# A change to a kernel

A Trainium2 kernel in Tile. Each change is traced through the code before it is run; then its result is given, and at the end why.

## The inputs

From the reference program:

~~~python
D_MODEL = 1024
BATCH = 1
SEQ = 256
DEPTH = 1
N_MEM = 256
EPS = 1e-6
NEG = -1e30
A_HEADS = 16
A_HEAD_DIM = 64
A_WIDTH = A_HEADS * A_HEAD_DIM
MOBA_BLOCK = 256
MOBA_TOPK = 3
MOBA_Q_CHUNK = 32
ROPE_THETA = 10000.0
B_HEADS = 8
B_KEY_DIM = 128
B_VAL_DIM = D_MODEL // B_HEADS
B_KEY_WIDTH = B_HEADS * B_KEY_DIM
B_VAL_WIDTH = B_HEADS * B_VAL_DIM
HGRN_CHUNK = 64
X_HEADS = 4
X_HEAD_DIM = D_MODEL // X_HEADS
FFN_HIDDEN = ((8 * D_MODEL + 3 * 256 - 1) // (3 * 256)) * 256
IN_WIDTHS = (A_WIDTH, A_WIDTH, A_WIDTH, B_KEY_WIDTH, B_KEY_WIDTH, B_VAL_WIDTH, B_VAL_WIDTH, D_MODEL, D_MODEL)
IN_WIDTH = A_WIDTH * 3 + B_KEY_WIDTH * 2 + B_VAL_WIDTH * 2 + D_MODEL * 2
kernel_name = "hybrid_moba_hgrn2_griffin_merge"
_drawn_inputs = setup_inputs
def setup_inputs(seed: int = 0) -> dict:
    key = jax.random.key(seed)
    ks = jax.random.split(key, 24)
    f32 = jnp.float32
    def w(k, shape, fan_in):
        return jax.random.normal(k, shape, f32) * (fan_in ** -0.5)
    def gain(k, shape):
        return 1.0 + 0.02 * jax.random.normal(k, shape, f32)
    x = jax.random.normal(ks[0], (BATCH, SEQ, D_MODEL), f32)
    mem = jax.random.normal(ks[1], (BATCH, N_MEM, D_MODEL), f32)
    offs = jax.random.randint(ks[2], (BATCH, 1), 0, 1024, dtype=jnp.int32)
    positions = offs + jnp.arange(SEQ, dtype=jnp.int32)[None, :]
    return {
        "x": x,
        "mem": mem,
        "positions": positions,
        "norm_mix_g": gain(ks[3], (DEPTH, D_MODEL)),
        "w_in": w(ks[4], (DEPTH, D_MODEL, IN_WIDTH), D_MODEL),
        "hgrn_lb_logits": 0.5 * jax.random.normal(ks[5], (DEPTH + 1, B_KEY_WIDTH), f32),
        "hgrn_norm_g": gain(ks[6], (DEPTH, B_VAL_WIDTH)),
        "w_br_attn": w(ks[7], (DEPTH, A_WIDTH, D_MODEL), A_WIDTH),
        "w_br_hgrn": w(ks[8], (DEPTH, B_VAL_WIDTH, D_MODEL), B_VAL_WIDTH),
        "w_out": w(ks[9], (DEPTH, D_MODEL, D_MODEL), D_MODEL),
        "norm_x_g": gain(ks[10], (DEPTH, D_MODEL)),
        "norm_mem_g": gain(ks[11], (DEPTH, D_MODEL)),
        "wq_x": w(ks[12], (DEPTH, D_MODEL, D_MODEL), D_MODEL),
        "wkv_x": w(ks[13], (DEPTH, D_MODEL, 2 * D_MODEL), D_MODEL),
        "wo_x": w(ks[14], (DEPTH, D_MODEL, D_MODEL), D_MODEL),
        "norm_ffn_g": gain(ks[15], (DEPTH, D_MODEL)),
        "w_ffn_in": w(ks[16], (DEPTH, D_MODEL, 2 * FFN_HIDDEN), D_MODEL),
        "w_ffn_out": w(ks[17], (DEPTH, FFN_HIDDEN, D_MODEL), FFN_HIDDEN),
        "final_norm_g": gain(ks[18], (D_MODEL,)),
    }
def setup_inputs(seed=0):
    import zlib
    import numpy as np
    out = dict(_drawn_inputs(seed))
    spreads = {}
    factors = {'norm_mix_g': 5.455,
     'hgrn_lb_logits': 2.782,
     'hgrn_norm_g': 7.919,
     'norm_x_g': 8.0,
     'norm_mem_g': 8.0,
     'norm_ffn_g': 17.293,
     'final_norm_g': 8.442}
    for name, (base, spread) in spreads.items():
        noise = np.random.default_rng([zlib.crc32(name.encode()), seed]).standard_normal(out[name].shape)
        drawn = base * np.exp(spread * noise) if base else spread * noise
        out[name] = __import__('jax').numpy.asarray(drawn.astype(out[name].dtype))
    for name, factor in factors.items():
        out[name] = (out[name] * factor).astype(out[name].dtype)
    return out
~~~

## The kernel

This version passes the check below. Parts that the changes do not touch are left out, as marked.

~~~python
import itertools
from contextlib import ExitStack
import numpy as np
import concourse.bass as bass
import concourse.bacc as bacc
import concourse.tile as tile
from concourse import mybir
from concourse.bass_utils import run_bass_kernel_spmd
F32 = mybir.dt.float32
F32R = mybir.dt.float32r
I32 = mybir.dt.int32
AF = mybir.ActivationFunctionType
ALU = mybir.AluOpType
AX = mybir.AxisListType
PSUM = bass.MemoryType.PSUM
S, D, NK = 256, 1024, 8
AH, HD = 16, 64
BH = 8
XH, XD = 4, 256
FH = 2816
NF = FH // 128
EPS = 1e-6
NEG = -1e30
LEAD = 2
TOKENS = ((0, 1), (1, 2), (2, 4), (4, 8))
WARM = 15
PIECES = (4, 2, 2)
D1, D2, D3, D4 = 6434.0, -0.01824188232421875, -3.5660341382026672e-06, 2.549093241608853e-10
C1, C2, C3 = 6.28125, 0.0019354820251464844, -1.748455600074497e-07
TWO_PI = 6.283185307179586
RND = 12582912.0
C_ID, C_MA, C_IF = 0, 128, 512
C_W = 544
# ... lines 34 to 36 left out
    def tgroup(name, base):
        return [("T", name, base + c * 512, kh) for c in range(2) for kh in range(2)]
# ... lines 39 to 56 left out
ORDER = plan()
SEVEN = ("P1", "P2", "P6", "P7", "P5", "P3", "P4")
def ffn_plan():
    def seven(q, **after):
        out = []
        for p in SEVEN:
            out.append(("P", q, p))
            out += [("O", o) for o in after.get(p, ())]
        return out
# ... lines 66 to 72 left out
FFN_PLAN = ffn_plan()
DOUBLES = (1, 3, 5, 7, 9)
PINNED = (5, 6)
FIRST = [0, 4, 1, 2, 3]
SPACING = 9
TURNS = {6: (0,), 10: (1,), 12: (2,), 19: (3,), 21: (4,), 28: (5,), 30: (6,), 38: (7,), 41: (8,)}
MIDWAY = {45: (9,)}
def lay(ws):
    out = np.empty((len(ORDER), 128, 2048), np.float32)
    for i, u in enumerate(ORDER):
# ... lines 83 to 85 left out
        elif u[0] == "T":
            w = ws[u[1]][u[3] * 512:(u[3] + 1) * 512, u[2]:u[2] + 512]
            if i < 3:
                n = PIECES[i]
                out[i].reshape(n, 128, 4 // n, 512)[...] = w.reshape(n, 4 // n, 128, 512).transpose(0, 2, 1, 3)
            else:
                out[i].reshape(128, 4, 512)[...] = w.reshape(4, 128, 512).transpose(1, 0, 2)
        elif u[0] == "I":
            o = out[i].reshape(128, 4, 512)
            for m in range(2):
                w = ws["w_ffn_in"][u[2] * 512:(u[2] + 1) * 512, m * FH + u[1] * 256:m * FH + (u[1] + 1) * 256]
                o[:, :, m * 256:(m + 1) * 256] = w.reshape(4, 128, 256).transpose(1, 0, 2)
        else:
            w = ws["w_ffn_out"][u[1] * 256:(u[1] + 1) * 256]
            out[i].reshape(128, 2, 1024)[...] = w.reshape(2, 128, 1024).transpose(1, 0, 2)
# ... lines 101 to 115 left out
def bc(ap, n, axis):
    shape = list(ap.shape)
    shape.insert(axis, n)
    return ap.unsqueeze(axis).to_broadcast(shape)
def build(tc, A, out):
    nc = tc.nc
    V, SC, G, PE, SY = nc.vector, nc.scalar, nc.gpsimd, nc.tensor, nc.sync
    with ExitStack() as ctx:
        def pool(name, bufs, **k):
            return ctx.enter_context(tc.tile_pool(name=name, bufs=bufs, **k))
# ... lines 126 to 133 left out
        def big(tag, name, shape=(128, 8, 256), dt=F32):
            return bp.tile(list(shape), dt, name=name, tag=tag)
        def t2(name, shape=(128, 512)):
            return ta.tile(list(shape), F32, name=name, tag="ta")
        def t2b(name, shape=(128, 512)):
            return tb.tile(list(shape), F32, name=name, tag="tb")
        def small(name, shape):
            return sp.tile([128] + list(shape), F32, name=name)
        def piece(ap, a):
            flat = ap.rearrange("p c -> (p c)")
            return flat[128 * a.start:128 * a.stop].rearrange("(p c) -> p c", p=128)
        def bank(name, shape=(128, 512)):
            return sm.tile(list(shape), F32, name=name, tag="sm")
        cst = cp.tile([128, C_IF], F32, name="cst")
        gv = cp.tile([128, 90], F32, name="gv")
        lm = cp.tile([128, 448], I32, name="lm")
        ifq, posi = gv[:, 56:88], gv[:, 88:90].bitcast(I32)
        nhalf = cp.tile([128, 4], F32, name="nhalf")
        ident = cst[:, C_ID:C_ID + 128]
        H = big("B0", "H", (128, 2, 1024))
        ones = cp.tile([128, 1], F32, name="ones")
        V.memset(nhalf, -0.5)
        V.memset(ones, 1.0)
        ready = {}
        made, at = [0], [0]
        def prep(tags=None, raw=None):
# ... lines 160 to 162 left out
            if raw is None:
                raw = wr.tile([128, 2048], F32, name="raw", tag="raw")
            if tags is None:
                hi = wh.tile([128, 2048], F32R, name="hi", tag="hi")
                lo = wl.tile([128, 2048], F32R, name="lo", tag="lo")
            else:
                hi = big(tags[0], "hix", (128, 2048), F32R)
                lo = big(tags[1], "lox", (128, 2048), F32R)
            pieces = 4 if first else 2
            n = 2048 // pieces
            sent = PIECES[i] if i < len(PIECES) else 1
            for c in range(sent if 0 < i < len(PIECES) else 0):
                a = slice(c * 2048 // sent, (c + 1) * 2048 // sent)
                SY.dma_start(raw[:, a], piece(A["w"][i], a))
# ... lines 177 to 186 left out
        def run(g):
            for _ in g:
                pass
        def nxt(lead=LEAD):
            i = at[0]
            at[0] += 1
            while made[0] <= min(i + lead, len(ORDER) - 1):
                run(prep())
            return ready.pop(i)
        bg, later = [], []
        def tick():
            todo = list(later)
            later.clear()
            for f in todo:
                f()
            for g in list(bg):
                if next(g, 0) == 0:
                    bg.remove(g)
        def start(g):
            bg.append(g)
        def drain(g):
            if g in bg:
                bg.remove(g)
            run(g)
        def mm3(ps, lh, ll, rh, rl, first, last):
            PE.matmul(ps, lh, rh, start=first, stop=False)
            PE.matmul(ps, lh, rl, start=False, stop=False)
            PE.matmul(ps, ll, rh, start=False, stop=last)
        def mm3t(ps, xh, xl, h, l, first, last):
            PE.matmul(ps, xh, h, start=first, stop=False)
            PE.matmul(ps, xh, l, start=False, stop=False)
            PE.matmul(ps, xl, h, start=False, stop=last)
        def by_k(w, k):
            return tuple(t.rearrange("p (k c) -> p k c", k=k) for t in w)
        def halves(dst, ps):
            u = t2("ku", (128, 256))
            SC.activation(u, ps[:, 1], AF.Copy)
            V.tensor_tensor(dst, ps[:, 0], u, op=ALU.add)
        def gemm_f(X2, evict):
            w = by_k(nxt(), 8)
            for m in range(2):
                a = slice(m * 128, (m + 1) * 128)
                ps = mm.tile([128, 2, 256], F32, name="psf", tag="mm")
                for k in range(8):
                    PE.matmul(ps, w[0][:, k, a], X2[:, :, k], start=k == 0, stop=False)
                    PE.matmul(ps[:, 0], w[1][:, k, a], X2[:, 0, k], start=False, stop=k == 7)
                evict(m, ps)
            tick()
        def t_part(ps, w, X, t, kh):
            a = slice(t * 128, (t + 1) * 128)
            for k in range(4):
                kk = kh * 4 + k
                mm3t(ps, X[0][:, kk, a], X[1][:, kk, a], w[0][:, k], w[1][:, k], kk == 0, kk == 7)
        def gemm_t(X, evict, between=()):
            between = list(between)
            pss = [mm.tile([128, 512], F32, name="pst", tag="mm") for _ in range(2)]
            for kh in range(2):
                w = by_k(nxt(), 4)
                for t in range(2):
                    t_part(pss[t], w, X, t, kh)
                    if between:
                        between.pop(0)()
                    if kh == 1:
                        evict(t, pss[t])
                tick()
        def split(src, hi, lo, scale=None):
            if scale is None:
                SC.activation(hi, src, AF.Copy)
                V.tensor_tensor(lo, src, hi.bitcast(F32), op=ALU.subtract)
            else:
                SC.activation(hi, src, AF.Copy, scale=scale)
                V.scalar_tensor_tensor(lo, src, scale, hi.bitcast(F32), op0=ALU.mult, op1=ALU.subtract)
        def rstd_of(ssq, name, n=2, mult=1.0 / D, eps=EPS):
            v = small("v_", [n])
            V.tensor_scalar(v, ssq, mult, eps, op0=ALU.mult, op1=ALU.add)
            r = cp.tile([128, n], F32, name="r_" + name)
            G.tensor_tensor(r, v, nhalf[:, :n], op=ALU.pow)
            return r
        def rows_of(r, name, tag):
            b = bank("rb")
            for t in range(2):
                PE.transpose(b[:, t * 128:(t + 1) * 128], r[:, t:t + 1].to_broadcast([128, 128]), ident)
            o = cp.tile([128, 256], F32, name="rows_" + name, tag=tag)
            SC.activation(o, b[:, :256], AF.Copy)
            return o
        def square(raw, c):
            a = slice(2 * c, 2 * c + 2)
            SC.activation(raw[:, a], raw[:, a], AF.Square)
            if c % 2 == 1:
                b = slice(2 * c - 2, 2 * c)
                V.tensor_tensor(raw[:, a], raw[:, a], raw[:, b], op=ALU.add)
        def feature_sum(raw):
            V.tensor_tensor(raw[:, 2:4], raw[:, 2:4], raw[:, 6:8], op=ALU.add)
            V.tensor_tensor(raw[:, 2], raw[:, 2], raw[:, 3], op=ALU.add)
        def feature_rstd(raw, name):
            ps = bank("ssq", (128, 2))
            for t in range(2):
                PE.matmul(ps[:, t:t + 1], raw[:, 2, t * 128:(t + 1) * 128], ones, start=True, stop=True)
            return rstd_of(ps, name)
        XX = big("P2", "XX", (128, 2, 8, 256), F32R)
        Xh, Xl = XX[:, 0], XX[:, 1]
        X = (Xh, Xl)
# ... lines 289 to 291 left out
        zero, still = t2b("zero", (128, 256)), tb.tile([128, 256], F32R, name="still", tag="tb")
# ... lines 293 to 298 left out
        def part_x(k):
            g1, xk = x0g[:, 256 + k:257 + k], xraw[:, k] if k else x0g[:, 0:256]
            if k:
                SC.activation(Xh[:, k], xk, AF.Copy, scale=g1)
            else:
                V.tensor_scalar(Xh[:, k], xk, g1, None, op0=ALU.mult)
            V.scalar_tensor_tensor(Xl[:, k], xk, g1, Xh[:, k].bitcast(F32), op0=ALU.mult, op1=ALU.subtract)
        def take_x(eng, a, b):
            eng.dma_start(xraw[:, a:b].rearrange("p k c -> p (k c)"), piece(A["xT"], slice(256 * a, 256 * b)))
        warm_act = cp.tile([128, 1], F32, name="warm_act")
# ... lines 309 to 321 left out
        Ct = cp.tile([128, 2, 64], F32, name="Ct")
        St = cp.tile([128, 2, 64], F32, name="St")
        def rope_tables():
            posf = small("posf", [2])
            G.tensor_copy(posf, posi)
            q = cp.tile([128, 7, 2, 32], F32, name="rt")
# ... lines 328 to 330 left out
            def rnd(o, src, c):
                G.tensor_scalar(o, src, c, None, op0=ALU.mult)
                G.tensor_scalar(o, o, RND, None, op0=ALU.add)
                G.tensor_scalar(o, o, RND, None, op0=ALU.subtract)
            def acc(o, a, c, b):
                G.tensor_scalar(u, a, float(c), None, op0=ALU.mult)
                G.tensor_tensor(o, u, b, op=ALU.add)
# ... lines 338 to 367 left out
            for i in range(2):
                rs = r_x[:, i:i + 1]
                for c in range(2):
                    G.tensor_scalar(Ct[:, i, c * 32:(c + 1) * 32], mh[:, i], rs, None, op0=ALU.mult)
                G.tensor_scalar(St[:, i, 0:32], m[:, i], rs, -1.0, op0=ALU.mult, op1=ALU.mult)
                G.tensor_scalar(St[:, i, 32:64], m[:, i], rs, None, op0=ALU.mult)
        rt = rope_tables()
        region = tc.manual_schedule(engines={mybir.EngineType.Pool})
# ... lines 376 to 378 left out
        lbt = cp.tile([128, 8], F32, name="lbt")
        oml = cp.tile([128, 8], F32, name="oml")
        l0, l1 = gv[:, V_L0:V_L0 + 8], gv[:, V_L1:V_L1 + 8]
        lx, le = (cp.tile([128, n], F32, name=z) for z, n in (("lx", 8), ("le", 16)))
        V.tensor_tensor(lx, l0, l1, op=ALU.max)
# ... lines 384 to 391 left out
        QK = big("P0", "QK", (128, 2, 16, 128))
        QP, KS = QK[:, 0], QK[:, 1]
        QQ = big("B6", "QQ", (128, 16, 192))
        gate_a = cp.tile([128, 8], F32, name="gate_a")
        gate_b = cp.tile([128, 8], F32, name="gate_b")
        V.tensor_scalar(gate_a, oml, 0.5, None, op0=ALU.mult)
        V.tensor_tensor(gate_b, lbt, gate_a, op=ALU.add)
        v4 = "p h (a b) -> p (h a) b"
        def turned(th, c, use):
            def turn():
                for b in range(2):
                    bk = bank("fT_", (128, 2, 256))
                    for j in range(2):
                        for t in range(2):
                            PE.transpose(bk[:, j, t * 128:(t + 1) * 128],
                                         th[t][:, (2 * b + j) * 128:(2 * b + j + 1) * 128], ident)
                    use(4 * c + 2 * b, bk)
            later.append(lambda: later.append(turn))
        def ev_f(c):
            th = {}
            def use(h0, bk):
                for j in range(2):
                    h = h0 + j
                    dst = fT[:, 2 * h:2 * h + 2].rearrange("p a b -> p (a b)")
                    if j == 0:
                        SC.activation(dst, bk[:, j], AF.Identity, scale=gate_a[:, h:h + 1], bias=gate_b[:, h:h + 1])
                    else:
                        V.tensor_scalar(dst, bk[:, j], gate_a[:, h:h + 1], gate_b[:, h:h + 1],
                                        op0=ALU.mult, op1=ALU.add)
                a = slice(2 * h0, 2 * h0 + 4)
                SC.activation(KS[:, a], fT[:, a], AF.Copy, scale=-1.0, bias=1.0)
            def ev(t, ps):
                th[t] = t2("fth")
                SC.activation(th[t], ps, AF.Tanh, scale=r_half[:, t:t + 1])
                if t == 1:
                    turned(th, c, use)
            return ev
        def ev_q(c):
            def ev(m, ps):
                a = slice(4 * c + 2 * m, 4 * c + 2 * m + 2)
                u = t2b("qu", (128, 256))
                halves(u, ps)
                V.tensor_tensor(u, u, rows_x, op=ALU.mult)
                q = QQ[:, a, 64:192]
                SC.activation(q, u.rearrange("p (a b) -> p a b", a=2), AF.Silu)
                V.tensor_tensor(QP[:, a], q, fT[:, a], op=ALU.mult)
                odd = QP[:, a].rearrange("p a (b c) -> p a b c", c=2)[:, :, :, 1]
                SC.activation(QQ[:, a, 0:64], odd, AF.Copy)
            return ev
# ... lines 441 to 448 left out
        pss = [[mm.tile([128, 512], F32, name="psg", tag="mm") for _ in range(2)] for _ in range(2)]
# ... lines 450 to 465 left out
        for t in range(2):
            SC.activation(junk[:, t], H[:, t], AF.Square, accum_out=ssqx[:, t:t + 1])
        r_x = rstd_of(ssqx, "x")
        next(rt)
        next(rt)
        r_half = cp.tile([128, 2], F32, name="r_half")
        V.tensor_scalar(r_half, r_x, 0.5, None, op0=ALU.mult)
# ... lines 473 to 483 left out
        ATS = big("P1", "ATS", (128, 40, 128))
        AT = ATS[:, 0:24]
# ... lines 486 to 488 left out
        def blocks(t3, L):
            v = t3.rearrange("p a (i w j) -> p a i w j", w=2, j=L)
            return v[:, :, :, 0, :], v[:, :, :, 1, :]
        def tview(L, g):
            if L == 1:
                return fT[:, 8 * g:8 * g + 8]
            off = {2: 0, 4: 1024, 8: 1536, 16: 1792, 32: 1920, 64: 1984}[L]
            n = 2048 // L
            v = Tt[:, off:off + n].rearrange("p (a b) -> p a b", a=16)
            return v[:, 8 * g:8 * g + 8]
        def level_one(g, bs):
            for b in bs:
                a0 = 8 * g + 2 * b
                ps = bank("l1", (128, 2, 192))
                for j in range(2):
                    PE.matmul(ps[:, j], KS[:, a0 + j], QQ[:, a0 + j], start=True, stop=True)
                V.tensor_tensor(at3[:, a0:a0 + 2], ps[:, :, 64:192], bc(ident, 2, 1), op=ALU.mult)
                _, up = blocks(at3[:, a0:a0 + 2], 1)
                V.copy_predicated(up[:, :, :, 0], bc(lm[:, 0:64], 2, 1), ps[:, :, 0:64])
        def widen(g, L, parts="qkt"):
# ... lines 509 to 511 left out
            if L < 64:
# ... lines 513 to 519 left out
                if "t" in parts:
                    G.tensor_tensor(tview(2 * L, g), T0, Tq, op=ALU.mult)
            else:
                v = "p (h t) b -> p h t b"
                Tf = tview(64, g).rearrange(v, t=2)
# ... lines 525 to 528 left out
        def pair_queries(g, L):
            ga = slice(8 * g, 8 * g + 8)
            n = 32 // L
            mv = [QQ[:, ga, 64 * i:64 * i + 64] for i in range(3)]
            SC.activation(mv[0].rearrange("p a (i j) -> p a i j", j=L), blocks(QP[:, ga], L)[1], AF.Copy)
            widen(g, L, "qt")
            wide = blocks(QP[:, ga], 2 * L)[1]
            SC.activation(mv[1].rearrange("p a (i j) -> p a i j", j=2 * L), wide, AF.Copy)
            near = tview(L, g).rearrange("p a (i w) -> p a i w", w=4)[:, :, :, 1]
            V.tensor_tensor(mv[2].rearrange("p a (i j) -> p a i j", j=2 * L), wide,
                            near.unsqueeze(3).to_broadcast([128, 8, n, 2 * L]), op=ALU.mult)
        def pair_levels(g, L, bs):
            for b in bs:
                a0 = 8 * g + 2 * b
                ps = bank("lp", (128, 2, 192))
                for j in range(2):
                    PE.matmul(ps[:, j], KS[:, a0 + j], QQ[:, a0 + j], start=True, stop=True)
                for i in range(3):
                    M = L if i == 0 else 2 * L
                    li = (1 if L == 2 else 4) + i
                    mask = lm[:, 64 * li:64 * li + 64].rearrange("p (i j) -> p i j", j=M)
                    V.copy_predicated(blocks(at3[:, a0:a0 + 2], M)[1], bc(mask, 2, 1),
                                      ps[:, :, 64 * i:64 * i + 64].rearrange("p a (i j) -> p a i j", j=M))
        def level(g, M):
# ... lines 553 to 563 left out
            elif M == 64:
# ... lines 565 to 568 left out
                V.tensor_copy(at3[0:64, ga, 64:128], ps[0:64])
            else:
                ps = bank("lv", (128, 4, 128))
                for j in range(4):
# ... lines 573 to 600 left out
        def hgrn_out(obh, obl):
            for g in range(2):
                for t in range(2):
                    ps = bank("ho", (128, 4, 128))
                    for j in range(4):
                        h = 4 * g + j
                        a = slice(h * 128, (h + 1) * 128)
                        if t == 0:
                            PE.matmul(ps[:, j], AT[:, 2 * h], Vb[:, 0, a], start=True, stop=True)
                        else:
                            PE.matmul(ps[:, j], AT[:, 16 + h], Vb[:, 0, a], start=True, stop=False)
                            PE.matmul(ps[:, j], AT[:, 2 * h + 1], Vb[:, 1, a], start=False, stop=True)
                    on = t2b("hon", (128, 4, 128))
                    SC.activation(on, ps, AF.Copy)
                    sq = t2("hsq", (128, 4, 128))
# ... lines 616 to 618 left out
                    V.tensor_scalar(v, ssq, 1.0 / 128.0, 128.0 * EPS, op0=ALU.mult, op1=ALU.add)
                    G.tensor_tensor(r, v, nhalf, op=ALU.pow)
                    a = slice(g * 512, (g + 1) * 512)
                    sg = sog[:, t, a].rearrange("p (a b) -> p a b", b=128)
# ... lines 623 to 637 left out
        def block(q, name):
            i, kh = {"11": (1, 0), "21": (1, 1), "12": (0, 0), "22": (0, 1)}[name]
            return A["w"][where["I", q + i, kh]]
        def block_sums():
            def add(t, q, name):
                tc.keep_in_program_order(G.dma_start(t, block(q, name), accum_op=ALU.add, max_dma_last_dim=8192))
            steps = {}
            def at_step(i, f):
                steps.setdefault(i, []).append(f)
            for g, q in enumerate(DOUBLES):
                t1, t2_, t3 = (dr.tile([128, 2048], F32, name="%s_%d" % (z, q)) for z in ("t1", "t2", "t3"))
# ... lines 649 to 656 left out
                if g == 0:
                    t4 = dr.tile([128, 2048], F32, name="t4")
# ... lines 659 to 674 left out
        def ev_v(dst, c, r):
            def ev(t, ps):
                SC.activation(dst[:, t, c * 512:(c + 1) * 512], ps, AF.Copy, scale=r[:, t:t + 1])
            return ev
# ... lines 679 to 687 left out
        def ev_rope(dst, c):
            def ev(t, ps):
                a = t2("ra")
                b = t2b("rb_")
                p3, a3, b3 = (z.rearrange("p (h d) -> p h d", d=64) for z in (ps, a, b))
                V.tensor_tensor(a3, p3, bc(Ct[:, t], 8, 1), op=ALU.mult)
# ... lines 694 to 696 left out
                def turn():
                    bk = bank("rT", (128, 4, 128))
                    for j in range(4):
                        PE.transpose(bk[:, j], a[:, j * 128:(j + 1) * 128], ident)
                    SC.activation(dst[:, 4 * c:4 * c + 4, t * 128:(t + 1) * 128], bk, AF.Copy)
# ... lines 702 to 708 left out
        def duo(hp):
# ... lines 710 to 715 left out
            for ps in ss:
                p = t2("ap", (128, 384))
                mx, nm, sums = small("amx", [2]), small("anm", [2]), small("asum", [2])
                for i, (u, w) in enumerate(parts):
                    V.tensor_tensor_reduce(out=p[:, u:w], in0=ps[:, u:w], in1=cst[:, C_MA + u:C_MA + w],
                                           op0=ALU.add, op1=ALU.max, scale=1.0, scalar=-3e38,
                                           accum_out=mx[:, i:i + 1])
                V.tensor_scalar(nm, mx, -0.125, None, op0=ALU.mult)
                for i, (u, w) in enumerate(parts):
                    SC.activation(p[:, u:w], p[:, u:w], AF.Exp, scale=0.125, bias=nm[:, i:i + 1],
                                  accum_out=sums[:, i:i + 1])
                V.reciprocal(sums, sums)
                for i, (u, w) in enumerate(parts):
# ... lines 729 to 732 left out
            for p in pr:
# ... lines 734 to 737 left out
                q = pt.tile([128, 384], F32, name="pT", tag="pt")
# ... lines 739 to 767 left out
        def ev_og(c):
            def ev(t, ps):
                th = t2("oth")
                xs = t2b("oxs")
                SC.activation(th, ps, AF.Tanh, scale=r_half[:, t:t + 1])
                SC.activation(xs, ps, AF.Copy, scale=r_half[:, t:t + 1])
                V.scalar_tensor_tensor(sog[:, t, c * 512:(c + 1) * 512], th, 1.0, xs,
                                       op0=ALU.add, op1=ALU.mult)
            return ev
# ... lines 777 to 783 left out
        def ev_g(dst, c):
            def ev(t, ps):
                SC.activation(dst[:, t, c * 512:(c + 1) * 512], ps, AF.Tanh, scale=r_half[:, t:t + 1])
            return ev
        def ev_yb(c):
            def ev(t, ps):
                d = tbt[:, t, c * 512:(c + 1) * 512]
                V.scalar_tensor_tensor(d, d, 1.0, ps, op0=ALU.add, op1=ALU.mult)
            return ev
        def ev_ya(c):
            def ev(t, ps):
                a = slice(c * 512, (c + 1) * 512)
                d = tat[:, t, a]
                V.scalar_tensor_tensor(d, d, 1.0, ps, op0=ALU.add, op1=ALU.mult)
                G.tensor_tensor(d, d, tbt[:, t, a], op=ALU.add)
                def turn():
                    bk = bank("mT", (128, 4, 128))
                    for j in range(4):
                        PE.transpose(bk[:, j], d[:, j * 128:(j + 1) * 128], ident)
                    ks, ts = slice(4 * c, 4 * c + 4), slice(t * 128, (t + 1) * 128)
                    split(bk, mh[:, ks, ts], ml[:, ks, ts])
                turns.append(turn)
# ... lines 806 to 845 left out
        ssq1 = cp.tile([128, 2, 2], F32, name="ssq1")
        ssq2 = cp.tile([128, 2, 2], F32, name="ssq2")
        def add_h(t, c, ps, scale, ssq):
            d = H[:, t, c * 512:(c + 1) * 512]
            if scale is None:
                V.tensor_tensor(d, ps, d, op=ALU.add)
            else:
                V.scalar_tensor_tensor(d, ps, scale, d, op0=ALU.mult, op1=ALU.add)
            j = t2b("hjunk")
            SC.activation(j, d, AF.Square, accum_out=ssq[:, t, c:c + 1])
        def rstd2(ssq, name):
            s = small("s2", [2])
            V.tensor_tensor(s, ssq[:, :, 0], ssq[:, :, 1], op=ALU.add)
            return rstd_of(s, name)
# ... lines 860 to 862 left out
        def turn_h1(b):
            ps = bank("h1T", (128, 2, 256))
            for j in range(2):
                for t in range(2):
                    k = 2 * b + j
                    PE.transpose(ps[:, j, t * 128:(t + 1) * 128], H[:, t, k * 128:(k + 1) * 128], ident)
            for j in range(2):
                k = 2 * b + j
                split(ps[:, j], h1h[:, k], h1l[:, k], gv[:, V_X + k:V_X + k + 1])
        def h1_work():
            yield 1
            yield 1
            turn_h1(0)
            turn_h1(1)
            yield 1
            yield 1
            turn_h1(2)
            turn_h1(3)
            one["r16"] = cp.tile([128, 2], F32, name="r16")
            V.tensor_scalar(one["r16"], rstd2(ssq1, "h1"), 1.0 / 16.0, None, op0=ALU.mult)
# ... lines 883 to 892 left out
        def ev_sum(dh, dl, c):
            def ev(m, ps):
                t = t2b("kx", (128, 256))
                halves(t, ps)
                d = 2 * c + m
                SC.activation(dh[:, d], t, AF.Copy)
                G.tensor_tensor(dl[:, d], t, dh[:, d].bitcast(F32), op=ALU.subtract)
            return ev
# ... lines 901 to 906 left out
        def ev_vx(c):
            def ev(t, ps):
                a = slice(c * 512, (c + 1) * 512)
                split(ps, vxh[:, t, a], vxl[:, t, a], mem["r"][:, t:t + 1])
            return ev
        gemm_t((Mh, Ml), ev_vx(0))
        drain(h1g)
        def scores(x):
# ... lines 915 to 922 left out
            for t in range(2):
                V.tensor_tensor_reduce(out=p[:, t], in0=ps[:, t], in1=mem["rows"], op0=ALU.mult, op1=ALU.max,
                                       scale=1.0, scalar=-3e38, accum_out=mx[:, t:t + 1])
            V.scalar_tensor_tensor(mx, mx, -1.0, one["r16"], op0=ALU.mult, op1=ALU.mult)
            for t in range(2):
                SC.activation(p[:, t], p[:, t], AF.Exp, scale=one["r16"][:, t:t + 1], bias=mx[:, t:t + 1],
                              accum_out=s[:, t:t + 1])
            V.reciprocal(s, s)
            for t in range(2):
# ... lines 932 to 948 left out
        def pv(x):
            po = bank("xo", (128, 2, 256))
            for i in range(2):
                a = slice(x * 256 + i * 128, x * 256 + (i + 1) * 128)
                for m in range(2):
                    mm3(po[:, i], vxh[:, m, a], vxl[:, m, a], ph[:, x, m], pl[:, x, m], m == 0, m == 1)
            split(po, oxh[:, 2 * x:2 * x + 2], oxl[:, 2 * x:2 * x + 2])
# ... lines 956 to 977 left out
        PAIRS = [None, None, None, "px", ("B7", "B14"), ("B10", "B11")]
        def halve(raw, n):
            def pin(z):
                if n in PINNED:
                    tc.keep_in_program_order(z)
            tags = PAIRS[n] if n < 6 else PAIRS[n % 4 + 2 if n % 4 == 1 else 0]
            if tags == "px":
                hi, lo = px[:, 0:2048], px[:, 2048:4096]
            elif tags:
                hi, lo = (big(tag, name, (128, 2048), F32R) for tag, name in zip(tags, ("hix", "lox")))
            else:
                hi = wh.tile([128, 2048], F32R, name="hi", tag="hi")
                lo = wl.tile([128, 2048], F32R, name="lo", tag="lo")
            for c in range(2):
                a = slice(c * 1024, (c + 1) * 1024)
                pin(SC.activation(hi[:, a], raw[:, a], AF.Copy))
            pieces = 2 if n < 2 else 1
            w = 2048 // pieces
            for c in range(pieces):
# ... lines 997 to 999 left out
        def fetch(src):
            tag = next(raws)
            raw = wr.tile([128, 2048], F32, name="raw", tag="raw") if tag is None else big(tag, "rawx", (128, 2048))
            SY.dma_start(raw, src)
            return raw
        def operand(q, name):
            if name == "P2" and q != DOUBLES[0]:
                blk[q] = big(next(homes), "b21", (128, 2048))
                tc.keep_in_program_order(SY.dma_start(blk[q], block(q, "21")))
                return blk[q]
            if name == "P4" and q in blk:
                return blk.pop(q)
            return fetch(scr[q][name] if name in scr[q] else block(q, {"P1": "11", "P2": "21", "P3": "22"}[name]))
        units = FFN_PLAN
        def prep_u(upto):
            while made_u[0] <= min(upto, len(units) - 1):
                n = FIRST[made_u[0]] if made_u[0] < len(FIRST) else made_u[0]
                made_u[0] += 1
                u = units[n]
                raw = operand(u[1], u[2]) if u[0] == "P" else fetch(A["w"][where[u]])
                pair[n] = halve(raw, n)
                if u[0] == "P" and u[1] in blk and u[2] == "P2":
                    G.dma_start(raw, scr[u[1]]["P6"], accum_op=ALU.add)
        def wo_part(ps, t, c, kh):
            t_part(ps, wo[2 * c + kh], (oxh, oxl), t, kh)
        ssq2 = cp.tile([128, 4], F32, name="ssq2")
        v2 = cp.tile([128, 2], F32, name="v2")
        r2 = cp.tile([128, 2], F32, name="r2")
        h2g = {}
        def add_h2(t, c, ps):
            d = H[:, t, c * 512:(c + 1) * 512]
            V.tensor_tensor(d, ps, d, op=ALU.add)
            SC.activation(t2b("hjunk"), d, AF.Square, scale=1.0 / 32.0, accum_out=ssq2[:, 2 * t + c:2 * t + c + 1])
        def rstd_h2(t):
            V.tensor_scalar(v2[:, t:t + 1], ssq2[:, 2 * t:2 * t + 1], ssq2[:, 2 * t + 1:2 * t + 2], EPS,
                            op0=ALU.add, op1=ALU.add)
            G.tensor_tensor(r2[:, t:t + 1], v2[:, t:t + 1], nhalf[:, :1], op=ALU.pow)
            hn = []
            for c in range(2):
                n = t2("hn")
                SC.activation(n, H[:, t, c * 512:(c + 1) * 512], AF.Copy, scale=r2[:, t:t + 1])
                hn.append(n)
            return hn
        def turn_h2(t, hn):
            for c in range(2):
                ks, ts = slice(4 * c, 4 * c + 4), slice(t * 128, (t + 1) * 128)
                bk = bank("h2T", (128, 4, 128))
                for j in range(4):
                    PE.transpose(bk[:, j], hn[c][:, j * 128:(j + 1) * 128], ident)
                g = t2("h2g", (128, 4, 128))
                V.tensor_tensor(g, bk, bc(gv[:, V_FFN + 4 * c:V_FFN + 4 * c + 4], 128, 2), op=ALU.mult)
                SC.activation(h2h[:, ks, ts], g, AF.Copy)
                V.tensor_tensor(h2l[:, ks, ts], g, h2h[:, ks, ts].bitcast(F32), op=ALU.subtract)
                h2g[t, c] = g
        hn0 = None
        for t in range(2):
            for c in range(2):
                ps = mm.tile([128, 512], F32, name="pso", tag="mm")
                if (t, c) == (1, 1):
                    turn_h2(0, hn0)
                for kh in range(2):
                    wo_part(ps, t, c, kh)
                add_h2(t, c, ps)
            if t == 0:
                hn0 = rstd_h2(0)
        hn1 = rstd_h2(1)
        hids = {}
        X2 = (h2h, h2l)
        hid, acc, psi, hm = {}, {}, {}, {}
        def gate(o, t, sign=1.0):
            ps = psi.pop((o, t))
            g = t2b("fg", (128, 256))
            SC.activation(g, ps[:, 0:256], AF.Silu, scale=sign)
            if o not in hm:
                hm[o] = t2("fu", (128, 2, 256))
            if sign < 0:
                V.scalar_tensor_tensor(hm[o][:, t], ps[:, 256:512], sign, g, op0=ALU.mult, op1=ALU.mult)
            else:
                V.tensor_tensor(hm[o][:, t], ps[:, 256:512], g, op=ALU.mult)
        def turn_hid(o):
            bk = mm.tile([128, 2, 256], F32, name="hidT", tag="mm")
            u = hm.pop(o)
            for t in range(2):
                for j in range(2):
                    PE.transpose(bk[:, j, t * 128:(t + 1) * 128], u[:, t, j * 128:(j + 1) * 128], ident)
            z = o // 2 % 2
            if z not in hids:
                hids[z] = big(("B7", "B14")[z], "hids", (128, 2, 2, 2, 256), F32R)
            hd = hids[z][:, o % 2]
            split(bk, hd[:, 0], hd[:, 1])
            hid[o] = hd
        def out_part(o, w, t, c, home=None, u=0, v=512):
            if home is None and (t, c) not in acc:
                acc[t, c] = bank("acc")
            ps = home or acc[t, c]
            ts, cs = slice(t * 128, (t + 1) * 128), slice(c * 512 + u, c * 512 + v)
            for k in range(2):
                hh, hl = hid[o][:, 0, k], hid[o][:, 1, k]
                mm3t(ps, hh[:, ts], hl[:, ts], w[0][:, k, cs], w[1][:, k, cs],
                     (o == 0 or home is not None) and k == 0, k == 1 and o >= NF // 2 - (2 if t and c else 1))
        def ffn_in(n, t):
            _, o, kh = units[n]
            if kh == 0:
                psi[o, t] = mm.tile([128, 512], F32, name="psi", tag="mm")
            t_part(psi[o, t], by_k(pair[n], 4), X2, t, kh)
            if kh == 1:
                gate(o, t)
        SS = big("P0", "SS", (128, 2, 4, 4, 128), F32R)
        def token_sums():
            a11, a12, a21, a22 = (h2g[t, c] for t in range(2) for c in range(2))
            def put(i, g):
                SC.activation(SS[:, 0, i], g, AF.Copy)
                V.tensor_tensor(SS[:, 1, i], g, SS[:, 0, i].bitcast(F32), op=ALU.subtract)
            V.tensor_tensor(a22, a22, a21, op=ALU.subtract)
            s2 = t2("s2", (128, 4, 128))
            V.scalar_tensor_tensor(s2, a22, -1.0, a11, op0=ALU.mult, op1=ALU.subtract)
            put(1, s2)
            yield
            V.tensor_tensor(a21, a11, a21, op=ALU.subtract)
            put(2, a21)
            put(0, a22)
            V.scalar_tensor_tensor(a12, s2, -1.0, a12, op0=ALU.mult, op1=ALU.subtract)
            put(3, a12)
        def tokens(name):
            if name in ("P1", "P2", "P4"):
                t, kh = {"P1": (0, 0), "P2": (0, 1), "P4": (1, 1)}[name]
                return [[z[:, 4 * kh + k, t * 128:(t + 1) * 128] for k in range(4)] for z in X2]
            i = {"P5": 0, "P6": 1, "P7": 2, "P3": 3}[name]
            return [[SS[:, z, i, k] for k in range(4)] for z in range(2)]
        def product(ps, name, w, first):
            xh, xl = tokens(name)
            for k in range(4):
                for i, (x, z) in enumerate(((xh, w[0]), (xh, w[1]), (xl, w[0]))):
                    PE.matmul(ps, x[k], z[:, k], start=first and k == 0 and i == 0, stop=k == 3 and i == 2,
                              skip_group_check=not first)
        bank_of, kept = {}, {}
        def keep(key, ps, home):
            SC.activation(home, ps, AF.Copy)
            kept[key] = home
        def whole(q, t, ps, key):
            c = t2("fc")
            if key == "4":
                V.scalar_tensor_tensor(c, ps, -1.0, kept.pop(key), op0=ALU.mult, op1=ALU.subtract)
            else:
                V.tensor_tensor(c, ps, kept.pop(key), op=ALU.add)
            psi[q, t] = c
            gate(q, t)
        def ffn_product(n):
            _, q, name = units[n]
            w = by_k(pair[n], 4)
            key = {"P1": "A", "P6": "A", "P5": "A", "P3": "A", "P2": "B", "P7": "F", "P4": "F"}[name]
            first = name in ("P1", "P2", "P7")
            if first:
                bank_of[key] = mm.tile([128, 512], F32, name="pq" + key, tag="mm")
            ps = bank_of[key]
            product(ps, name, w, first)
            if name == "P1":
                keep("1", ps, t2("f1"))
            elif name == "P2":
                whole(q + 1, 0, ps, "1")
            elif name == "P6":
                keep("2", ps, gf[:, 1024:1536])
            elif name == "P5":
                keep("4", ps, gf[:, 1536:2048])
                whole(q, 1, bank_of["F"], "4")
            elif name == "P3":
                psi[q, 0] = ps
                gate(q, 0, -1.0)
            elif name == "P4":
                whole(q + 1, 1, ps, "2")
        def ffn_out(n):
            w = by_k(pair[n], 2)
            for t in range(2):
                for c in range(2):
                    out_part(units[n][1], w, t, c)
                if t == 0:
                    for o in MIDWAY.get(n, ()):
                        turn_hid(o)
        prep_u(4)
        ffn_product(0)
        prep_u(5)
        ffn_product(1)
        turn_h2(1, hn1)
        prep_u(6)
        sums = token_sums()
        ffn_in(2, 0)
        next(sums)
        ffn_in(3, 0)
        run(sums)
        for n in (2, 3):
            ffn_in(n, 1)
        prep_u(7)
        for n in range(4, len(units) - 2):
            if n != 6:
                prep_u(max(n + 3, min(n + 4, 9)))
            for o in TURNS.get(n, ()):
                turn_hid(o)
            prep_u(n + 3)
            u = units[n]
            if u[0] == "I":
                for t in range(2):
                    ffn_in(n, t)
            elif u[0] == "P":
                ffn_product(n)
            else:
                ffn_out(n)
        n = NF // 2 - 1
        wa, wb = (by_k(pair[len(units) - 2 + i], 2) for i in range(2))
        out_part(n - 1, wa, 0, 0)
        turn_hid(n)
        out_part(n - 1, wa, 0, 1)
        out_part(n - 1, wa, 1, 0)
        for c in range(2):
            out_part(n, wb, 0, c)
        out_part(n - 1, wa, 1, 1)
        out_part(n, wb, 1, 0)
        ends = [mm.tile([128, 256], F32, name="end", tag="mm") for _ in range(2)]
        for i in range(2):
            out_part(n, wb, 1, 1, ends[i], 256 * i, 256 * i + 256)
        ssq3 = cp.tile([128, 5], F32, name="ssq3")
        hg3 = {i: big(tag, "hg3", (128, 512)) for tag, i in zip(("B10", "B11", "B12"), ((0, 0), (0, 1), (1, 0)))}
        v3 = cp.tile([128, 3], F32, name="v3")
        rs = [cp.tile([128, 1], F32, name="r_f%d" % t) for t in range(2)]
        def add_out(ps, t, u, w):
            d = H[:, t, u:w]
            V.tensor_tensor(d, ps, d, op=ALU.add)
        def mean_part(i, t, u, w):
            SC.activation(t2b("hjunk")[:, :w - u], H[:, t, u:w], AF.Square, scale=1.0 / 32.0,
                          accum_out=ssq3[:, i:i + 1])
        def gain(t, c):
            a = slice(c * 512, (c + 1) * 512)
            G.tensor_tensor(hg3[t, c], H[:, t, a], gfin[:, a], op=ALU.mult)
        def power(t, i):
            G.tensor_tensor(rs[t], v3[:, i:i + 1], nhalf[:, :1], op=ALU.pow)
        def send(eng, t, u, w):
            eng.dma_start(out[t * 128:(t + 1) * 128, u:w], H[:, t, u:w])
        E = mybir.EngineType
        with tc.manual_schedule(engines={E.Activation, E.DVE, E.Pool, E.SP}):
            add_out(acc[0, 0], 0, 0, 512)
            mean_part(0, 0, 0, 512)
            gain(0, 0)
            add_out(acc[0, 1], 0, 512, 1024)
            mean_part(1, 0, 512, 1024)
            gain(0, 1)
            add_out(acc[1, 1], 1, 512, 1024)
            V.tensor_scalar(v3[:, 0:1], ssq3[:, 0:1], ssq3[:, 1:2], EPS, op0=ALU.add, op1=ALU.add)
            power(0, 0)
            SC.activation(H[:, 0, 0:512], hg3[0, 0], AF.Copy, scale=rs[0])
            send(SY, 0, 0, 512)
            add_out(acc[1, 0], 1, 0, 512)
            mean_part(2, 1, 0, 512)
            gain(1, 0)
            for i in range(2):
                add_out(ends[i], 1, 512 + 256 * i, 768 + 256 * i)
                mean_part(3 + i, 1, 512 + 256 * i, 768 + 256 * i)
            V.tensor_scalar(H[:, 0, 512:1024], hg3[0, 1], rs[0], None, op0=ALU.mult)
            send(SY, 0, 512, 1024)
            V.tensor_scalar(v3[:, 1:2], ssq3[:, 2:3], ssq3[:, 3:4], EPS, op0=ALU.add, op1=ALU.add)
            V.tensor_scalar(v3[:, 2:3], ssq3[:, 4:5], v3[:, 1:2], None, op0=ALU.add)
            power(1, 2)
            SC.activation(H[:, 1, 0:512], hg3[1, 0], AF.Copy, scale=rs[1])
            send(SC, 1, 0, 512)
            for i in range(2):
                a = slice(512 + 256 * i, 768 + 256 * i)
                V.scalar_tensor_tensor(H[:, 1, a], H[:, 1, a], rs[1], gfin[:, a], op0=ALU.mult, op1=ALU.mult)
                send(SY, 1, a.start, a.stop)
def kernel(**inputs):
    a = {k: np.asarray(v) for k, v in inputs.items()}
    def cols(v):
        return v.reshape(8, 128).T
    def tokens(v):
        return np.ascontiguousarray(v[0].reshape(2, 128, D).transpose(1, 0, 2))
    def feats(v):
        return np.ascontiguousarray(v[0].T.reshape(8, 128, S).transpose(1, 0, 2))
    def by_piece(v):
        return np.concatenate([v[:, i:j].reshape(-1) for i, j in TOKENS]).reshape(128, 8 * S)
    ws = {k: a[k][0] for k in ("w_in", "w_br_attn", "w_br_hgrn", "w_out", "wq_x", "wkv_x", "wo_x",
                               "w_ffn_in", "w_ffn_out")}
    cst, lm = constants()
    lg = a["hgrn_lb_logits"]
    positions = np.ascontiguousarray(a["positions"][0].reshape(2, 128).T).astype(np.int32, copy=False)
    arrays = {
        "w": lay(ws),
        "xT": by_piece(feats(a["x"])),
        "x0g": np.ascontiguousarray(np.concatenate([feats(a["x"])[:, 0], cols(a["norm_mix_g"][0])], axis=1)),
        "xtok": tokens(a["x"]),
        "mT": feats(a["mem"]),
        "gv": np.ascontiguousarray(np.concatenate(
            [cols(a[k][0]) for k in ("norm_mix_g", "norm_x_g", "norm_mem_g", "norm_ffn_g", "hgrn_norm_g")]
            + [cols(lg[0]), cols(lg[1]), cst[:, C_IF:], positions.view(np.float32)], axis=1)),
        "gfin": np.ascontiguousarray(a["final_norm_g"].reshape(1, D)),
        "cst": np.ascontiguousarray(cst[:, :C_IF]),
        "lm": lm,
    }
    nc = bacc.Bacc("TRN2", target_bir_lowering=False, num_devices=1, dynamic_dma_scratch_size=1024)
    aps = {k: nc.dram_tensor(k, v.shape, mybir.dt.from_np(v.dtype), kind="ExternalInput").ap()
           for k, v in arrays.items()}
    out = nc.dram_tensor("out", (S, D), F32, kind="ExternalOutput").ap()
    with tile.TileContext(nc) as tc:
        with tc.manual_schedule(engines={mybir.EngineType.PE}):
            build(tc, aps, out)
    r = run_bass_kernel_spmd(nc, [arrays], core_ids=[0])
    return r.results[0]["out"].reshape(1, S, D)
~~~

## The check

Each version is built for the chip and then run in the instruction-level simulator with its race detector on. The run must end, and the outputs must be finite and agree with the reference within bounds. A version can fail by a data race, a semaphore race, a deadlock, NaN or inf, wrong values, a read of memory that it has not written, or a refusal by the build. The simulator fills memory that was never written with NaN and refuses most reads of bytes that still belong to an earlier tile. Tile gives a tile its slot at its first write; tiles of one tag take their slots in the order in which the code first writes them, while other ready work may be reordered; a deadlock over slots is found when the kernel is built.

## Change 1, to the kernel above

~~~diff
--- before.py
+++ after.py
@@ -1230,7 +1230,7 @@
             a = slice(c * 512, (c + 1) * 512)
             G.tensor_tensor(hg3[t, c], H[:, t, a], gfin[:, a], op=ALU.mult)
         def power(t, i):
-            G.tensor_tensor(rs[t], v3[:, i:i + 1], nhalf[:, :1], op=ALU.pow)
+            G.scalar_tensor_tensor(rs[t], v3[:, i:i + 1], ssq3[:, 2:3], nhalf[:, :1], op0=ALU.add, op1=ALU.pow)
         def send(eng, t, u, w):
             eng.dma_start(out[t * 128:(t + 1) * 128, u:w], H[:, t, u:w])
         E = mybir.EngineType
~~~

### Trace

1. The diff has one hunk with one line, inside `power(t, i)`. `G.tensor_tensor(rs[t], v3[:, i:i + 1], nhalf[:, :1], op=ALU.pow)` becomes `G.scalar_tensor_tensor(rs[t], v3[:, i:i + 1], ssq3[:, 2:3], nhalf[:, :1], op0=ALU.add, op1=ALU.pow)`. It touches `rs`, `v3`, `nhalf` and, newly, column 2 of `ssq3`, all [128, 1] operands. No tag, shape, PSUM bank or explicit semaphore changes.

2. Meaning of the new form. The kernel's other uses, such as `V.scalar_tensor_tensor(d, ps, scale, d, op0=ALU.mult, op1=ALU.add)`, fix it as (in0 op0 scalar) op1 in1. So `rs[t] = (v3[:, i] + ssq3[:, 2]) ** -0.5`. The two callers are `power(0, 0)` and `power(1, 2)`.

3. Operand legality. `ssq3` is `cp.tile([128, 5], F32, name="ssq3")`, and `v3`, `nhalf` and `rs` come from `cp` too. The passing code uses `cp` tiles on Pool, so none of these is a PSUM operand, which the Trainium skill's PSUM page forbids to GpSimd. All are F32 and 128 partitions. Whether Pool takes this two-operation form with pow is not stated by the Trainium skill; the printed lines show G with `tensor_scalar` of two operations and `tensor_tensor` with pow, but no `G.scalar_tensor_tensor`. That stays an uncertainty rather than a finding.

4. Who writes `ssq3[:, 2:3]`? `mean_part(i, ...)` writes one column through `accum_out=ssq3[:, i:i + 1]`. Column 0 comes from `mean_part(0, 0, 0, 512)`, column 1 from `mean_part(1, 0, 512, 1024)`, column 2 from `mean_part(2, 1, 0, 512)`, and columns 3 and 4 from the loop's `mean_part(3 + i, ...)`. No memset of `ssq3` appears after its `tile()` call, and that call stands among the printed final lines, so no omitted earlier line can write it under that name.

5. First trip, `power(0, 0)`. The printed order is `mean_part(0...)`, `mean_part(1...)`, `V.tensor_scalar(v3[:, 0:1], ssq3[:, 0:1], ssq3[:, 1:2], EPS, ...)`, `power(0, 0)`, then `SC.activation(H[:, 0, 0:512], hg3[0, 0], AF.Copy, scale=rs[0])`, and only later `mean_part(2, 1, 0, 512)`. The read of column 2 precedes its only write in program order.

6. Could a schedule run the write first all the same? The block is under `tc.manual_schedule(engines={E.Activation, E.DVE, E.Pool, E.SP})`, so ACT keeps its written order. On ACT, the activation with `scale=rs[0]` stands before `mean_part(2, ...)`, and it needs `rs[0]`, which `power(0, 0)` produces. The column 2 write therefore follows the Pool read through a chain of data dependency and ACT order. The tracked dependency on column 2 is a write after a read, which orders it the same way. No race arises; the early read is certain.

7. What do the bytes hold? Columns 0 and 1 of the tile are written, so the tile has its slot, but column 2 of all 128 partitions has no write under `ssq3`. Never-written bytes hold NaN in the simulator; bytes of an earlier tile are refused. Either way the read is of memory this tile has not written. A NaN let through would go into `rs[0]`, then `H[:, 0, 0:512]` and `H[:, 0, 512:1024]`, both sent to `out`.

8. Second trip, `power(1, 2)`. Column 2 is written by now. `v3[:, 1:2]` is column 2 plus column 3 plus EPS, and `v3[:, 2:3]` adds column 4. The new instruction adds column 2 again, so the first half of row group 1 counts twice in the mean square. With halves of similar size, `rs[1]` becomes about 1.5 ** -0.5, or 0.82 of its proper value. This is a second, finite fault, met later.

9. Ranking. The unwritten read in `power(0, 0)` is certain on every schedule and comes before the doubled term of step 8. NaN in the output would be its consequence only if the NaN were let through. A build refusal of the Pool instruction would come earlier, but nothing printed supports it. The forecast is a failure by a read of never-written memory.

Verdict before the run: it reads memory that it has not written, or goes out of bounds (chance of passing: 2 in 100).

### Result

The version was refused by the build.

~~~text
ValueError: I-5351: Engine Pool is invalid for TensorScalarPtr instruction. Must be DVE. A scalar_tensor_tensor runs only on the Vector engine (DVE), and the compiler refuses the program. Use nc.vector.scalar_tensor_tensor
  line 1300, in kernel: build(tc, aps, out)
  line 1246, in build: power(0, 0)
  line 1233, in power: G.scalar_tensor_tensor(rs[t], v3[:, i:i + 1], ssq3[:, 2:3], nhalf[:, :1], op0=ALU.add, op1=ALU.pow)
~~~

## Trying a fix

Message I-5351 says that Pool is invalid for a `scalar_tensor_tensor`, which runs only on DVE. Line 1233, set by the change, issues it through `G`; `power(0, 0)` at line 1246 reaches it first. Step 3 left this open. No other printed line has `G.scalar_tensor_tensor`. A repair needs the add and the pow as two Pool `tensor_tensor` instructions, a form that the printed lines use on `G` for both operations; that keeps both on Pool. Steps 5 and 8 name what the refusal hides: column 2 is unwritten at `power(0, 0)` and doubled at `power(1, 2)`. So the added column becomes `t + 1`, that is 1 and then 2, and the two `V.tensor_scalar` sums leave that column out.

~~~diff
--- before.py
+++ after.py
@@ -1231,5 +1231,6 @@
             G.tensor_tensor(hg3[t, c], H[:, t, a], gfin[:, a], op=ALU.mult)
         def power(t, i):
-            G.scalar_tensor_tensor(rs[t], v3[:, i:i + 1], ssq3[:, 2:3], nhalf[:, :1], op0=ALU.add, op1=ALU.pow)
+            G.tensor_tensor(rs[t], v3[:, i:i + 1], ssq3[:, t + 1:t + 2], op=ALU.add)
+            G.tensor_tensor(rs[t], rs[t], nhalf[:, :1], op=ALU.pow)
         def send(eng, t, u, w):
             eng.dma_start(out[t * 128:(t + 1) * 128, u:w], H[:, t, u:w])
@@ -1243,5 +1244,5 @@
             gain(0, 1)
             add_out(acc[1, 1], 1, 512, 1024)
-            V.tensor_scalar(v3[:, 0:1], ssq3[:, 0:1], ssq3[:, 1:2], EPS, op0=ALU.add, op1=ALU.add)
+            V.tensor_scalar(v3[:, 0:1], ssq3[:, 0:1], EPS, None, op0=ALU.add)
             power(0, 0)
             SC.activation(H[:, 0, 0:512], hg3[0, 0], AF.Copy, scale=rs[0])
@@ -1255,5 +1256,5 @@
             V.tensor_scalar(H[:, 0, 512:1024], hg3[0, 1], rs[0], None, op0=ALU.mult)
             send(SY, 0, 512, 1024)
-            V.tensor_scalar(v3[:, 1:2], ssq3[:, 2:3], ssq3[:, 3:4], EPS, op0=ALU.add, op1=ALU.add)
+            V.tensor_scalar(v3[:, 1:2], ssq3[:, 3:4], EPS, None, op0=ALU.add)
             V.tensor_scalar(v3[:, 2:3], ssq3[:, 4:5], v3[:, 1:2], None, op0=ALU.add)
             power(1, 2)
~~~

Pool gets only `tensor_tensor`, so I-5351 should go. Row group 0 sums columns 0 and 1, row group 1 columns 2, 3 and 4, each once with EPS; every column is written before its read. Pool waits on ACT for the added column, which precedes `power` in both calls, so the manual order gives no cycle. The in-place pow follows a tracked write of the same partitions. Only rounding order differs, and no tile is added; the remaining risk is small. Chance of passing: 95 in 100.

The patched version passed the check.

The run confirms that the program builds and passes in the simulator; the patched version was not run on a chip. It cures the refusal and both faults in the sums. It gives up the fused instruction and the fixed column 2, which the first call no longer reads. "Pool gets only `tensor_tensor`" holds inside `power`; elsewhere `G` also issues `tensor_scalar` and `tensor_copy`. No run tested one edit alone. "A repair needs" says too much: the two `tensor_tensor` instructions are one way to keep the work on Pool.

## Why change 1 failed

The rule is the build's: a `scalar_tensor_tensor` may be issued on the Vector engine alone, and `G` is `nc.gpsimd`. The refusal comes from the form of the instruction, before the contents of any operand matter. Before the change, `power` was a `tensor_tensor` with `op=ALU.pow`, a form that the passing kernel builds on Pool.

The trace in hindsight. Step 3 reached the deciding point without settling it: it left the missing `G.scalar_tensor_tensor` as "an uncertainty rather than a finding". Step 9 then set a build refusal aside because "nothing printed supports it". That was the false step, and the forecast of a read of never-written memory was wrong, since the build refused the program first.

A pattern did point there: in the kernel before the change every printed `scalar_tensor_tensor` is issued through `V`, while the compute on `G` is `tensor_tensor`, `tensor_scalar` and `tensor_copy`. Even `acc` in `rope_tables` is a `G.tensor_scalar` followed by a `G.tensor_tensor`, a multiply and add that one `scalar_tensor_tensor` would do. That is evidence, not proof; the rule itself is the builder's.

Steps 4 to 8 find the unwritten read of `ssq3[:, 2:3]` and the column counted twice. Both follow from the printed code, but no run showed them: the failing version gave no program, and the patched version has neither. It adds column 1 in `power(0, 0)` and column 2 in `power(1, 2)`, each left out of the sum before it.

To carry over. When a change swaps a Pool instruction for another form, settle first whether that engine accepts the form: a `scalar_tensor_tensor` must be on the Vector engine, and the build refuses it on Pool before any fault in the data is met.
